# A change to a kernel

A Trainium2 kernel in raw Bass. Each change is traced through the code before it is run; then its result is given, and at the end why.

## The inputs

From the reference program:

~~~python
D_MODEL = 1024
BATCH = 1
SEQ = 1024
DEPTH = 1
EPS = 1e-6
POOL_WINDOWS = (2, 4, 8, 16)
POOL_GROUP = D_MODEL // 8
POOL_WIDTH = len(POOL_WINDOWS) * POOL_GROUP
DIL_PAIRS = ((128, 1), (512, 4), (2048, 16))
DIL_HEADS_PER_GROUP = 4
DIL_HEADS = len(DIL_PAIRS) * DIL_HEADS_PER_GROUP
DIL_HEAD_DIM = 64
DIL_QKV_WIDTH = DIL_HEADS * DIL_HEAD_DIM
DIL_OUT_WIDTH = DIL_HEADS_PER_GROUP * DIL_HEAD_DIM
REL_BUCKETS = 32
REL_MAX_DIST = 2048
SB_HEADS = 4
SB_HEAD_DIM = 128
SB_WIDTH = SB_HEADS * SB_HEAD_DIM
SB_BLOCK = 128
S5_WIDTH = D_MODEL // 2
S5_CH = 16
S5_GROUPS = S5_WIDTH // S5_CH
S5_STATE = 64
FFN_HIDDEN = ((8 * D_MODEL + 3 * 256 - 1) // (3 * 256)) * 256
N_BRANCHES = 4
IN_WIDTH = POOL_WIDTH + 3 * DIL_QKV_WIDTH + 3 * SB_WIDTH + S5_WIDTH
BRANCH_WIDTHS = (POOL_WIDTH, DIL_OUT_WIDTH, SB_WIDTH, S5_WIDTH)
BRANCH_WIDTH = sum(BRANCH_WIDTHS)
DN_HEAD_DIM = 128
DN_WIDTH = D_MODEL // 2
DN_HEADS = DN_WIDTH // DN_HEAD_DIM
SHORT_CONV = 4
GLA_VAL_DIM = 128
def setup_inputs(seed=0):
    out = dict(first_inputs(seed))
    for name, value in second_inputs(seed + 1).items():
        if name != "x":
            out[name + "_2"] = value
    return out
def setup_inputs(seed=0):
    import zlib
    import numpy as np
    out = dict(_drawn_inputs(seed))
    spreads = {}
    factors = {'pool_scale': 3.018,
     's5_a_re': 200.0,
     's5_a_im': 62.72,
     's5_log_dt': 64.0,
     's5_b_re': 64.0,
     's5_b_im': 64.0,
     's5_c_re': 64.0,
     's5_c_im': 64.0,
     'ffn_norm_g': 2.955}
    for name, (base, spread) in spreads.items():
        noise = np.random.default_rng([zlib.crc32(name.encode()), seed]).standard_normal(out[name].shape)
        drawn = base * np.exp(spread * noise) if base else spread * noise
        out[name] = jnp.asarray(drawn.astype(out[name].dtype))
    for name, factor in factors.items():
        out[name] = (out[name] * factor).astype(out[name].dtype)
    return out
~~~

## The kernel

This version passes the check below. Parts that the changes do not touch are left out, as marked.

~~~python
import math
import numpy as np
import concourse.bass as bass
from concourse import mybir
from concourse.alu_op_type import AluOpType as ALU
F32 = mybir.dt.float32
F32R = mybir.dt.float32r
I32 = mybir.dt.int32
ACT = mybir.ActivationFunctionType
AXX = mybir.AxisListType.X
T = 1024
NEG = -1.0e30
# ... lines 13 to 21 left out
for _n, _w in (("attn_g", 8), ("ffn_g", 8), ("fin_g", 8), ("ln0_g", 8), ("ln0_b", 8), ("ln1_g", 8), ("ln1_b", 8),
               ("ln2_g", 8), ("ln2_b", 8), ("pool_s", 4), ("s5_d", 4), ("c", 8), ("b_ada", 48), ("conv", 48),
# ... lines 24 to 77 left out
def weight_plan():
    plan = []
    def tiles(name, fts, kt, k0=0):
        for ft in fts:
            plan.append((name, ft, k0, kt))
    def merge(b, kt, beside=()):
        for ft in range(9):
            if ft < 8 and (b, ft) not in EARLY:
                plan.append(("w_gate", b * 8 + ft, 0, 8))
            if ft == 1:
                plan.extend(("w_in", x, 0, 8) for x in beside)
            if ft:
                plan.append((f"w_br{b}", ft - 1, 0, kt))
# ... lines 91 to 141 left out
TB = 4 * T
SHARED = {
    "parts_hi": "xn_hi gx_hi ys5_hi yp_hi yd_hi ysb_hi mx_hi hn_hi f1_hi ln0_hi ox_hi ln1_hi f2_hi",
    "parts_lo": "xn_lo gx_lo ys5_lo yp_lo yd_lo ysb_lo mx_lo hn_lo f1_lo ln0_lo ox_lo ln1_lo f2_lo",
    "pe_sums": "x_ss f1_ss rfin_ss ln0_s ln0_ss ln1_s ln1_ss ln2_s ln2_ss ln2_total gn_ss unit_ss ada_mm bias_mm pool_mm G_mm",
    "pe_turned": "s5_ut s5_wt s5_yt yd_t dil_vT sb_vT abt_t tok kt_t gl_kT",
    "act_roots": "xn_rstd_ln xn_rstd f1_root_ln f1_root rfin_ln rfin ln0_root_ln ln0_root ln1_root_ln ln1_root ln2_root_ln ln2_root "
                 "gn_root_ln gn_root unit_root_ln unit_root",
    "act_squares": "x_sq sq t1_sq ln0_sq ln1_sq ln2_sq ln2_mu_sq gn_sq unit_sq",
# ... lines 151 to 173 left out
    "proj_dve": "conv unit vt",
# ... lines 175 to 199 left out
    def give(self, kind, *which):
        return self.count(kind, which, 1)
# ... lines 202 to 205 left out
class Counted:
    def then_inc(self, *a):
        return self
# ... lines 209 to 212 left out
    def copy(self, *a, **k):
        return self
    def dma_start(self, *a, **k):
        return self
    def matmul(self, *a, **k):
        return self
    def memset(self, *a, **k):
        return self
# ... lines 221 to 228 left out
    def tensor_copy(self, *a, **k):
        return self
# ... lines 231 to 243 left out
    def wait_ge(self, kind, *which):
        if (kind, which) == (self.own, (0,)):
            return
        name, value = self.signals.at(kind, which)
        if value > self.past.get(name, 0):
            self.e.wait_ge(self.signals.sems[name], value)
            self.past[name] = value
    def step(self):
        self.n += 1
        return self.signals.give(self.own, self.n)
# ... lines 254 to 256 left out
    def next_product(self, name, ft, k0=0):
# ... lines 258 to 261 left out
class Pairs:
    def __init__(self, aps):
        self.aps, self.read_by, self.place = aps, {}, {}
    def take(self, pe, ring, name, *until):
        p = ring[0]
        ring.append(ring.pop(0))
# ... lines 268 to 274 left out
def build(nc, A, out, scr, spill, bsc, hid):
    from contextlib import ExitStack
    ctx = ExitStack()
    with ctx:
        sig = Signals(lambda kind: ctx.enter_context(nc.semaphore(kind)))
        give, land = sig.give, sig.land
        named = [0]
        def mem(name, addr, shape, dt=F32):
            named[0] += 1
            h = nc.alloc_sbuf_tensor_at(f"{name}_{named[0]}", list(shape), dt, offset=addr)
            return h[tuple(slice(None) for _ in shape)]
        def tile(name, addr, dt=F32):
            return mem(name, addr, [128, T], dt)
        PS = ctx.enter_context(nc.psum_tensor("PS", [128, 8, 512], F32))
        banks = [PS[:, i, :] for i in range(8)]
        pairs = [PS[:, 2 * i:2 * i + 2, :].rearrange("p a b -> p (a b)") for i in range(4)]
        psum = Pairs(pairs)
        bank = Pairs(banks)
        base = (nc.sbuf_base + 63) // 64 * 64
        V = mem("V", base, [128, NV])
        ident = mem("ident", base + 1728, [128, 128])
        mod = mem("mod", base + 2240, [128, 48])
        cond = mem("cond", base + 2432, [128, 8])
        comb = mem("comb", base + 2496, [128, 64])
        ones = mem("ones", base + 2752, [128, 128])
        epsc = mem("epsc", base + 3264, [128, 1])
        ring_at = base + 3328
        raws = [mem("raw", ring_at + n * TB, [128, 8, 128]) for n in range(RING)]
        whis = [mem("whi", ring_at + (3 + n) * TB, [128, 8, 128], F32R) for n in range(RING)]
        wlos = [mem("wlo", ring_at + (6 + n) * TB, [128, 8, 128], F32R) for n in range(RING)]
        base0 = ring_at + 9 * TB
        for n in range(5):
            whis.append(mem("khi", base0 + (6 + 2 * n) * TB, [128, 8, 128], F32R))
            wlos.append(mem("klo", base0 + (7 + 2 * n) * TB, [128, 8, 128], F32R))
        XH = [mem("xhi", base0, [128, 8, T], F32R), mem("xlo", base0 + 8 * TB, [128, 8, T], F32R)]
        heap = base0 + 16 * TB
        y_at = heap + 8 * TB
        work_at = heap + 16 * TB
        Y = [mem("yhi", y_at, [128, 4, T], F32R), mem("ylo", y_at + 4 * TB, [128, 4, T], F32R)]
# ... lines 314 to 328 left out
        def weights_hi(act, i):
# ... lines 330 to 333 left out
            act.e.copy(whis[place(i)][:, ks, :], raws[i % RING][:, ks, :]).then_inc(*give("w_hi", i))
# ... lines 335 to 339 left out
        def begin_sp(sp, name, ft, k0=0):
# ... lines 341 to 344 left out
        def begin_act(act, name, ft, k0=0):
# ... lines 346 to 349 left out
        def begin_dve(dve, name, ft, k0=0):
# ... lines 351 to 355 left out
        half = [slice(0, 512), slice(512, 1024)]
# ... lines 357 to 359 left out
        def half_steps(pe, i, ps, xs, hf, order=None, done=True, signal=None):
            s, kt = place(i), PLAN[i][3]
            pe.wait_ge("w_lo", i)
            for at, k in enumerate(order or range(kt)):
                hi, lo, ready = xs[k]
                pe.wait_ge(*ready[hf])
                for n, (w, x) in enumerate(((whis, hi), (whis, lo), (wlos, hi))):
# ... lines 367 to 370 left out
        def product_steps(pe, ring, name, ft, xs, *until, k0=0, order=None):
# ... lines 372 to 377 left out
            for at, k in enumerate(order or range(kt)):
                hi, lo, ready = xs[k]
                pe.wait_ge(*ready)
                for n, (w, x) in enumerate(((whis, hi), (whis, lo), (wlos, hi))):
# ... lines 382 to 390 left out
        def sum_over_partitions(pe, ps, x, first, last, *signal):
            for h in range(2):
                ins = pe.e.matmul(ps[:, h * 512:(h + 1) * 512], ones, x[:, h * 512:(h + 1) * 512], start=first, stop=last)
            if signal:
                ins.then_inc(*give(*signal))
# ... lines 396 to 406 left out
        def hi_of(act, dst, src, *signal):
            act.e.copy(dst, src).then_inc(*give(*signal))
        def lo_of(dve, dst, src, hi, *signal):
            dve.e.tensor_tensor(dst, src, hi.bitcast(F32), ALU.subtract).then_inc(*give(*signal))
# ... lines 411 to 443 left out
        def input_pe(pe):
            total = psum.take(pe, [2], "x_ss", ("xn_rstd_ln", 1))
            pe.wait_ge("c_ones")
            for k in range(8):
                pe.wait_ge("x_sq", k, 0)
                pe.e.matmul(total[:, half[0]], ones, xtmp[k % 3][:, half[0]], start=(k == 0), stop=(k == 7)).then_inc(*give("x_ss", k, 0))
# ... lines 450 to 452 left out
            for k in range(8):
                next(steps[0])
                next(steps[1])
                if 3 <= k < 7:
                    pe.wait_ge("x_add", k - 3)
                    pe.e.matmul(total[:, half[1]], ones, squared[2 * k - 6], start=(k == 3), stop=(k == 6)).then_inc(*give("x_ss", k - 3, 1))
# ... lines 459 to 466 left out
        def input_act(act):
# ... lines 468 to 477 left out
            def high(k, hf):
                act.wait_ge("xn_g", k, hf)
                hi_of(act, XH[0][:, k, half[hf]], xtmp[k % 3][:, half[hf]], "xn_hi", k, hf)
# ... lines 481 to 488 left out
                    square(2 * k, 1)
                    square(2 * k + 1, 1)
            root(1)
            weights_hi(act, 2)
            for k in range(8):
                high(k, 1)
            act.wait_ge("c_vecs")
            act.e.activation(cond, vec("c", 0, 8), ACT.Silu).then_inc(*give("cond"))
        def input_dve(dve):
            dve.e.memset(ones, 1.0).then_inc(*give("c_ones"))
            dve.e.memset(epsc, EPS).then_inc(*give("c_eps"))
            powers = s5_powers(dve)
            next(powers)
            weights_lo(dve, 0)
            def low(k, hf):
                dve.wait_ge("xn_hi", k, hf)
                lo_of(dve, XH[1][:, k, half[hf]], xtmp[k % 3][:, half[hf]], XH[0][:, k, half[hf]], "xn_lo", k, hf)
            for hf in range(2):
                dve.wait_ge("xn_rstd", hf)
# ... lines 508 to 531 left out
        XN = [(hi, lo, ready[1]) for hi, lo, ready in XNH]
# ... lines 533 to 706 left out
        def beside_act(act, slot):
            for kind, p in slot_events(slot, 6, 2):
# ... lines 709 to 711 left out
                else:
                    act.wait_ge("prod", BESIDE0 + p)
                    if name == "w_in":
                        act.e.copy(U[:, ft - 34, :], psum.of(BESIDE0 + p)).then_inc(*give("s5_u", ft - 34))
# ... lines 716 to 831 left out
        def s5_act(act):
            def u_tile(f):
                i = begin_act(act, "w_in", 34 + f)
                act.wait_ge("prod", i)
                act.e.copy(U[:, f, :], psum.of(i)).then_inc(*give("s5_u", f))
# ... lines 837 to 840 left out
            for hf in range(2):
                for gl in range(2):
                    act.wait_ge("s5_kmm", hf)
                    g = slice(16 * hf + gl, 16 * hf + 16, 2)
                    act.e.copy(Ks[:, g, :], psum.of(f"s5k{hf}{gl}")[0:16, :].rearrange("p (a b) -> p a b", a=8)).then_inc(*give("s5_ks", hf, gl))
# ... lines 846 to 851 left out
            for hf in range(2):
                def turned_inputs():
                    for fl in range(2):
# ... lines 855 to 858 left out
                        act.e.copy(work[3 + fl].rearrange("p (g s c) -> p g s c", g=8, s=8),
# ... lines 860 to 862 left out
                        act.e.copy(Ug[:, 8 * fl:8 * fl + 8, :], v8(psum.of(f"s5ut{f}1"))).then_inc(*give("s5_ug", f))
                        beside_act(act, f"ut{hf}{fl}1")
                def turned_weights():
                    for n in range(2):
                        act.wait_ge("s5_wt", hf, n)
                        act.e.copy(WT[n], v8(psum.of(f"s5wt{hf}{n}"))).then_inc(*give("s5_wT", hf, n))
# ... lines 869 to 877 left out
                for fl in range(2):
                    f = 2 * hf + fl
                    act.wait_ge("s5_h", hf, 1)
                    for gl in range(2):
                        act.wait_ge("s5_y", f)
                        act.e.copy(work[fl].rearrange("p (t j g c) -> p g t j c", t=8, j=4, g=2)[:, gl, :, :, :],
                                   psum.of(f"s5y{f}").rearrange("p (g j t c) -> p g t j c", g=2, j=4, t=8)[:, gl, :, :, :]).then_inc(*give("s5_yc", f, gl))
                    beside_act(act, f"y{hf}{fl}")
            for f in range(4):
# ... lines 887 to 889 left out
                hi_of(act, Y[0][:, f, :], U[:, f, :], "gx_hi", f)
# ... lines 891 to 898 left out
            for f in range(4):
                act.wait_ge("glu", f)
                hi_of(act, Y[0][:, f, :], U[:, f, :], "ys5_hi", f)
        def s5_dve(dve):
# ... lines 903 to 1006 left out
            for f in range(4):
                dve.wait_ge("gx_hi", f)
                lo_of(dve, Y[1][:, f, :], U[:, f, :], Y[0][:, f, :], "gx_lo", f)
# ... lines 1010 to 1019 left out
            for f in range(4):
                dve.wait_ge("ys5_hi", f)
                lo_of(dve, Y[1][:, f, :], U[:, f, :], Y[0][:, f, :], "ys5_lo", f)
# ... lines 1023 to 1064 left out
        def cond_pe(pe, j0):
            _, ada = COND[j0]
            for i in range(16):
                yield
                j = j0 + i // 8
                if i % 8 == 7:
# ... lines 1071 to 1074 left out
                    for f in range(8):
                        ins = pe.e.matmul(ps[:, f:f + 1], ada[i // 8][:, f * 128:(f + 1) * 128], ones[:, 0:1], start=True, stop=True)
# ... lines 1077 to 1183 left out
        def early_act(act, gates, into, clear):
            for n, (b, ft) in enumerate(gates):
# ... lines 1186 to 1190 left out
                if (b, ft) in RAW:
                    act.e.copy(into, psum.of(i)).then_inc(*give("gate_raw", b, ft))
# ... lines 1193 to 1242 left out
        def pool_act(act):
            act.wait_ge("merged", 3, 7)
            act.wait_ge("mod", 1)
            for g in range(4):
# ... lines 1247 to 1250 left out
                act.e.copy(psets[g % 2][0][:, PADW:], psum.of(i)).then_inc(*give("pool_u", g))
                if g >= 1:
                    pool_mix_act(act, g - 1)
        def pool_mix_act(act, g):
# ... lines 1255 to 1258 left out
            hi_of(act, Y[0][:, g, :], src[:, PADW:], "yp_hi", g)
# ... lines 1260 to 1288 left out
        def pool_mix_dve(dve, g):
            src = window_tiles(g)[3]
            dve.wait_ge("yp_hi", g)
            lo_of(dve, Y[1][:, g, :], src[:, PADW:], Y[0][:, g, :], "yp_lo", g)
        def pool_rest_sp(sp):
            sp.wait_ge("yp_lo", 3)
        blkm = mem("blk", y_at, [128, 128])
        dbias = mem("dbias", y_at + 512, [128, 4, 256])
        Qs = [mem("Qs", y_at + 4608 + n * 8192, [128, 2, T]) for n in range(2)]
# ... lines 1298 to 1422 left out
        def dil_act(act):
# ... lines 1424 to 1444 left out
            def values(g, blk):
# ... lines 1446 to 1451 left out
                act.e.copy(dP[u % 2][:, :, 0:nk, :], tv[:, :, 0:nk, :]).then_inc(*give("dil_p", u))
            act.wait_ge("merged", 0, 7)
            act.wait_ge("mod", 3)
            for g in range(3):
                if g == 0:
                    drive([queries(0)])
                for n in range(4):
# ... lines 1459 to 1463 left out
                    act.e.copy(o, psum.of(i).rearrange("p (l r) -> p l r", r=DILS[g])).then_inc(*give("dil_k" if n < 2 else "dil_v", g, n % 2))
# ... lines 1465 to 1576 left out
        def combine_act(act):
# ... lines 1578 to 1585 left out
            act.e.copy(sb_first[1], psum.of(i)).then_inc(*give("sb_q0", 1))
# ... lines 1587 to 1591 left out
            act.e.copy(sb_first[2], psum.of(i)).then_inc(*give("sb_q0", 2))
# ... lines 1593 to 1645 left out
        wk_at = [(work_at + 18432 + 4096 * n, work_at + 18432 + 4096 * n + 2048) for n in range(4)]
# ... lines 1647 to 1675 left out
        def sb_pe(pe):
# ... lines 1677 to 1688 left out
            def weights(u):
                cs, n = u["cs"], u["n"]
                _, _, hi, lo = sbwk[n % 4]
# ... lines 1692 to 1697 left out
                if u["kb"] > 0:
                    c = bank.take(pe, col, f"sbc{n}", ("sb_acc", n, 1))
                    pe.e.matmul(c[:, cs], rO, hi[:, cs], start=True, stop=False)
                    pe.e.matmul(c[:, cs], rO, lo[:, cs], start=False, stop=True).then_inc(*give("sb_e", n, 1))
# ... lines 1702 to 1745 left out
        def sb_act(act):
# ... lines 1747 to 1757 left out
            def parts(u):
# ... lines 1759 to 1761 left out
                act.e.copy(hi[:, cs], t2[:, cs]).then_inc(*give("sb_hi", n))
# ... lines 1763 to 1772 left out
            def values(u):
                if u["kb"] == 0:
                    h, qc = u["h"], u["qc"]
                    act.wait_ge("sb_o", u["n"])
                    act.e.copy(Y[0][:, h, qc * 512:qc * 512 + 512], bank.of(f"sbo{h}{qc}")).then_inc(*give("ysb_hi", h, qc))
            def qkv(h):
                for name, ft, fn in (("sb_q", 22, None), ("sb_k", 26, None), ("sb_v", 30, None)):
# ... lines 1780 to 1798 left out
                    if name == "sb_v":
                        act.wait_ge("prod", i)
                        act.wait_ge("sb_vT", h - 1, 1)
                        act.e.copy(sbv, psum.of(i)).then_inc(*give("sb_v", h))
# ... lines 1803 to 1806 left out
            act.e.copy(rU, negU).then_inc(*give("sb_ones", 0))
            act.wait_ge("sb_mo")
            act.e.copy(rO, negO).then_inc(*give("sb_ones", 1))
# ... lines 1810 to 1828 left out
        def sb_pool(pool):
            def mask(t, ds, *signal):
                pool.e.affine_select(out=t[:, ds], in_=t[:, ds], pattern=[[1, 128]], compare_op=ALU.is_gt,
                                     fill=0.0, base=0, channel_multiplier=-1).then_inc(*give(*signal))
# ... lines 1833 to 1844 left out
        def sb_dve(dve):
# ... lines 1846 to 1850 left out
            def parts(u):
                cs, n = u["cs"], u["n"]
                _, t2, hi, lo = sbwk[n % 4]
                dve.wait_ge("sb_hi", n)
                dve.e.tensor_tensor(lo[:, cs], t2[:, cs], hi[:, cs].bitcast(F32), ALU.subtract).then_inc(*give("sb_lo", n))
# ... lines 1856 to 1960 left out
        def out_act(act):
# ... lines 1962 to 1965 left out
            for ft in range(8):
# ... lines 1967 to 1970 left out
                act.e.activation(sq_tmp if ft else sq_acc, X2[:, ft, :], ACT.Square).then_inc(*give("sq", ft))
# ... lines 1972 to 1978 left out
        def out_dve(dve):
# ... lines 1980 to 1982 left out
            def add_square(ft):
                dve.wait_ge("sq", ft)
                dve.wait_ge("sq_add", ft - 1) if ft > 1 else dve.wait_ge("sq", 0)
# ... lines 1986 to 2020 left out
        GSG = [mem("gsg", tmp_at + 4160 * n, [128, T + FPAD]) for n in range(2)]
        GCB = [tile("gcb", tmp_at + 8320 + n * TB) for n in range(2)]
# ... lines 2023 to 2147 left out
        def sum_hi(act, f, j):
# ... lines 2149 to 2154 left out
            act.e.copy(TF[j][0], SUMS[f][SUM_AT[j]]).then_inc(*give("t_hi", f, j))
# ... lines 2156 to 2159 left out
        def seven_pe(pe, f, i):
            a, b = pe.next_product(UP[f], i), pe.next_product(UP[f], 22 + i)
            s12, s34 = pe.next_product(UP[f] + "_s12", i), pe.next_product(UP[f] + "_s34", i)
            def part(unit, at, x, name, read, *signal):
                w, ps = unit % RING, bank.take(pe, fast, (name, f, i), read)
                pe.wait_ge("w_lo", unit)
# ... lines 2166 to 2169 left out
            part(a, 0, B11, "p1", ("sv_p1", f, i), "sv_1", f, i)
            part(a, 4, B21, "p2", ("sv_c11", f, i), "prod", a)
            pe.wait_ge("t_lo", f, 4)
            part(b, 4, TF[4], "p4", ("sv_c21", f, i), "prod", b)
            pe.wait_ge("t_lo", f, 1)
            part(s12, 0, TF[1], "p5", ("sv_p5", f, i), "sv_5", f, i)
            part(s12, 4, TF[2], "p6", ("sv_u2", f, i), "prod", s12)
            part(s34, 0, TF[3], "p7", ("sv_u3", f, i), "sv_7", f, i)
            part(s34, 4, B22, "p3", ("sv_c12", f, i), "prod", s34)
        def p1_act(act, f, i):
# ... lines 2180 to 2187 left out
            act.e.copy(P1, bank.of(("p1", f, i))).then_inc(*give("sv_p1", f, i))
        def p5_act(act, f, i):
# ... lines 2190 to 2192 left out
            act.e.copy(P5, bank.of(("p5", f, i))).then_inc(*give("sv_p5", f, i))
# ... lines 2194 to 2221 left out
        def hidden_hi(act, f, i, src):
# ... lines 2223 to 2231 left out
            hi_of(act, HS[i % 2][0], src, f"f{f}_hi", i)
        def hidden_lo(dve, f, i, src):
# ... lines 2234 to 2236 left out
            lo_of(dve, HS[i % 2][1], src, HS[i % 2][0], f"f{f}_lo", i)
# ... lines 2238 to 2250 left out
        def ffn1_pe(pe):
            for i in range(PLAIN[0]):
                product(pe, dense, "w_up", i, HN, ("f1_gate", i))
                if i == 0:
                    ps = psum.take(pe, dense, "f1_ss", ("f1_root_ln",))
                    pe.wait_ge("sq_add", 7)
                    sum_over_partitions(pe, ps, sq_acc, True, True, "f1_ss")
# ... lines 2258 to 2432 left out
        def down_half(pe, f, ft, hf, hs, inside=None):
# ... lines 2434 to 2440 left out
            steps = half_steps(pe, i, ps, [(hi, lo, (ready, ready)) for hi, lo, ready in hs], hf, signal=again)
# ... lines 2442 to 2451 left out
        def ffn2_act(act):
# ... lines 2453 to 2459 left out
            for n, (i, v) in enumerate(plain):
                act.wait_ge("prod", j)
                raw = psum.of(j)
# ... lines 2463 to 2469 left out
                act.e.copy(GSG[v][:, FPAD:], raw).then_inc(*give("f2_raw", v, i))
# ... lines 2471 to 2514 left out
        def ffn2_dve(dve):
            def conv(v, i):
                ft, raw, dst = 22 * v + i, GSG[v], GCB[v]
                dve.wait_ge("f2_tap", v, i)
                dve.e.scalar_tensor_tensor(dst, raw[:, 1:T + 1], vec("fconv", 44 + ft), dst, ALU.mult, ALU.add).then_inc(*dve.step())
                dve.wait_ge(*dve.last)
                dve.e.scalar_tensor_tensor(dst, raw[:, 0:T], vec("fconv", ft), dst, ALU.mult, ALU.add).then_inc(*give("f2_conv", v, i))
# ... lines 2522 to 2533 left out
            for n, (i, v) in enumerate(plain):
# ... lines 2535 to 2538 left out
                conv(v, i)
# ... lines 2540 to 2546 left out
            for i in range(PLAIN[1], 22):
# ... lines 2548 to 2550 left out
                else:
                    conv(0, i - 1)
                conv(1, i - 1)
# ... lines 2554 to 2561 left out
            for c, k0, n in PARTS[:LAST]:
                for ft in range(8):
                    j = begin_dve(dve, "w_down2", ft, k0)
                    if c == 0 and ft == 0:
                        conv(0, 21)
                        conv(1, 21)
# ... lines 2568 to 2594 left out
        HX = [(hi, lo, ready[1]) for hi, lo, ready in HX1]
        HX2 = [(XH[0][:, k, :], XH[1][:, k, :], (("ln1_lo", k, 0), ("ln1_lo", k, 1))) for k in range(8)]
        WHOLE2 = [(hi, lo, ready[1]) for hi, lo, ready in HX2]
        sm = tile("sm", y_at)
        ltmp = [None] + [[tile("ltmp", at + n * TB) for n in range(4)] for at in (y_at + 6 * TB, base0)]
        lmu = [None] + [tile("lmu", at) for at in (y_at + 4 * TB, tmp_at + 8320 + 3 * TB)]
        lrstd = [None] + [tile("lrstd", at) for at in (y_at + 5 * TB, base0 + 5 * TB)]
        sum1 = tile("sum1", y_at + 14656 + 9 * TB)
# ... lines 2603 to 2612 left out
        def ln_sum_pe(pe, ln, hf, total, ready):
            ps = bank.take(pe, [6], f"{ln}_s{hf}", (f"{ln}_mu", hf))
            pe.wait_ge(*ready, hf)
            pe.e.matmul(ps, ones, total[:, half[hf]], start=True, stop=True).then_inc(*give(f"{ln}_s", hf))
        def ln_square(ln, k, hf):
            return ltmp[int(ln[2])][k % 4][:, half[hf if hf else k // 4]]
        def ln_square_pe(pe, ln, k, hf):
# ... lines 2620 to 2622 left out
            pe.e.matmul(bank.of(f"{ln}_ss{hf}"), ones, ln_square(ln, k, hf), start=(k == 0), stop=(k == 7)).then_inc(*give(f"{ln}_ss", k, hf))
        def ln_total_pe(pe, ln):
            ps = bank.take(pe, [7], f"{ln}_ss0", (f"{ln}_root_ln", 0))
            pe.wait_ge(f"{ln}_add", 7)
            pe.e.matmul(ps, ones, ln_square(ln, 0, 0), start=True, stop=True).then_inc(*give(f"{ln}_ss", 7, 0))
# ... lines 2628 to 2657 left out
        def ln_last_act(act, ln, k, hf, X):
# ... lines 2659 to 2668 left out
            hi_of(act, XH[0][:, k, half[hf]], modulated(k, hf), f"{ln}_hi", k, hf)
        def ln_lo_dve(dve, ln, k, hf):
            dve.wait_ge(f"{ln}_hi", k, hf)
            lo_of(dve, XH[1][:, k, half[hf]], modulated(k, hf), XH[0][:, k, half[hf]], f"{ln}_lo", k, hf)
# ... lines 2673 to 2698 left out
        L0 = [between[2:9], [mem("l0", y_at + TB + n * TB // 2, [128, 512]) for n in range(7)]]
        def ln0_sum_pe(pe, hf):
            ps = bank.take(pe, [7], f"ln0_s{hf}", ("ln0_mu", hf))
            pe.wait_ge("t1_sum", 7, hf)
            pe.e.matmul(ps, ones, tail_sum[hf], start=True, stop=True).then_inc(*give("ln0_s", hf))
        def ln0_rfin_pe(pe, hf):
            ps = bank.take(pe, [6], f"rfin{hf}", ("rfin_ln", hf))
            pe.wait_ge("t1_add", 7, hf)
            pe.e.matmul(ps, ones, tail_sq[:, half[hf]], start=True, stop=True).then_inc(*give("rfin_ss", hf))
        ln0_squares = L0[0][0:4] + between[9:13]
        def ln0_total_pe(pe):
            ps = bank.take(pe, [7], "ln0_ss0", ("ln0_w", 0))
            pe.wait_ge("ln0_add", 7)
            pe.e.matmul(ps, ones, ln0_squares[0], start=True, stop=True).then_inc(*give("ln0_ss", 7, 0))
# ... lines 2713 to 2716 left out
        def ln0_square_pe(pe, k, hf):
# ... lines 2718 to 2720 left out
            pe.e.matmul(bank.of(f"ln0_ss{hf}"), ones, L0[hf][k % 4], start=(k == 0), stop=(k == 7)).then_inc(*give("ln0_ss", k, hf))
# ... lines 2722 to 2734 left out
        def ln0_last_act(act, k, hf):
# ... lines 2736 to 2743 left out
            hi_of(act, XH[0][:, k, half[hf]], t, "ln0_hi", k, hf)
# ... lines 2745 to 2769 left out
        def ln0_lo_dve(dve, k, hf):
            dve.wait_ge("ln0_hi", k, hf)
            lo_of(dve, XH[1][:, k, half[hf]], L0[hf][k % 4], XH[0][:, k, half[hf]], "ln0_lo", k, hf)
# ... lines 2773 to 2831 left out
        upper = mem("upper", y_at + 2 * TB, [128, 128])
        mS = mem("mS", y_at + 8704, [128, 128])
        mT = mem("mT", y_at + 9216, [128, 128])
        lev = mem("lev", y_at + 9728, [128, 896])
        abt = mem("abt", y_at + 13312, [128, 8, 8])
        beta, la, t1_, gl, G, nG, eG, kl = (mem("g", y_at + 13568 + 128 * n, [128, 8, 4]) for n in range(8))
        Gb = t1_
        na = mem("na", y_at + 14592, [128, 4])
        fl = lambda z: z.rearrange("p a b -> p (a b)")
        ft_at = y_at + 14656
        FQ = mem("FT", ft_at, [128, 4, 2, T])
        FT = [[FQ[:, h, n, :] for n in range(2)] for h in range(4)]
        mG = mem("mG", ft_at + 10 * TB, [128, 128])
# ... lines 2845 to 2857 stand in the diff
                WK_USES += [("z", ft, (f"away{ft - 12}", 0))]
            elif kind == "gv":
                WK_USES += [("v", ft, ("tok", ft))]
# ... lines 2861 to 2866 stand in the diff
                eng.wait_ge(*WK_USES[n - 4][2])
        def proj_dst(ft):
            h = ft % 4
            return FT[h][0] if ft < 4 else FT[h][1] if ft < 8 else work_tile("v", ft)
        GQ = [tile("gq", at_ft(4)), tile("gq", at_ft(0))]
        GK = [tile("gk", at_ft(5)), tile("gk", at_ft(1))]
# ... lines 2873 to 2880 left out
        gbl, gel = ([mem("gbl", wk_at + 4 * TB + 128 * hp + 64 * n, [128, 16]) for hp in range(2)] for n in range(2))
# ... lines 2882 to 2886 left out
        G_STEPS = ("gate", "sum", "exp", "kd", "kT", "at", "st0", "st1", "o", "sq", "root", "d", "parts")
# ... lines 2888 to 2893 left out
        def away_landed(eng, hp):
            if hp:
                for n in range(2):
                    eng.wait_ge(f"away{4 + n}", "lo")
                    eng.wait_ge(f"away{8 + n}", "hi")
        def gla_pe(pe, hp, step):
# ... lines 2900 to 2953 left out
            elif step == "root":
                for hh, ring in enumerate(([3], dense)):
# ... lines 2956 to 2958 left out
                    sum_over_partitions(pe, ps, GR[hp][hh], True, True, "gn_ss", f, 0)
        def gla_act(act, hp, step):
# ... lines 2961 to 2981 left out
            elif step == "kT":
# ... lines 2983 to 2986 left out
                act.e.copy(kdt[hp].rearrange("p a b -> p (a b)"), psum.of(f"glk{hp}")).then_inc(*give("gl_kdt", hp))
            elif step == "o":
                for hh in range(2):
                    act.wait_ge("gl_o", hp, hh)
                    act.wait_ge("gl_kd", hp, 1)
                    act.e.copy(GO[hp][hh], psum.of(f"glo{hp}{hh}")).then_inc(*give("gl_oc", hp, hh))
            elif step == "sq":
# ... lines 2994 to 3002 left out
            elif step == "parts":
                for hh in range(2):
                    f = 4 + 2 * hp + hh
                    act.wait_ge("gn_d", f, 0)
                    hi_of(act, GHI[hp][hh], GO[hp][hh], "ox_hi", f, 0)
        def gla_dve(dve, hp, step):
# ... lines 3009 to 3063 left out
            elif step == "sq":
# ... lines 3065 to 3075 left out
            elif step == "parts":
                for hh in range(2):
                    f = 4 + 2 * hp + hh
                    dve.wait_ge("ox_hi", f, 0)
                    lo_of(dve, GLO[hp][hh], GO[hp][hh], GHI[hp][hh], "ox_lo", f, 0)
# ... lines 3081 to 3083 left out
        PARK_OF = [("unit", 0), ("unit", 4), ("unit", 1), ("unit", 5), ("vt", 8), ("vt", 9)]
        def store_heads(sp, hp):
            for hh in range(2):
                n = 2 * hp + hh
                sp.wait_ge("ox_lo", 4 + n, 0)
                sp.e.dma_start(spill[:, 12 + n, :], GLO[hp][hh].bitcast(F32)).then_inc(*land(f"away{4 + n}", "lo"))
# ... lines 3090 to 3093 left out
        def proj_sp(sp):
            puts = iter(range(8))
            for slot, (kind, ft) in enumerate(PROJ):
# ... lines 3097 to 3107 left out
                if kind == "z":
                    sp.wait_ge("z_out", ft)
                    sp.e.dma_start(spill[:, 8 + ft - 12, :], work_tile("z", ft)).then_inc(*land(f"away{ft - 12}", 0))
# ... lines 3111 to 3132 left out
            sp.wait_ge("away6", "lo")
            unparked(sp, 5)
        def proj_pe(pe):
            later = []
            def projected():
                todo = later[:]
                del later[:]
                for f in todo:
                    f()
            def gates():
                ps = psum.take(pe, dense, "abt", ("abt", 1))
                pe.wait_ge("sm")
                transposed(pe, ps, sm, 8, "abt_t")
                later.append(lambda: later.append(decays))
            def decays():
                ps = psum.take(pe, dense, "G", ("G", 1))
                pe.wait_ge("la")
                pe.wait_ge("c_upper")
                pe.e.matmul(ps[:, 0:32], upper, fl(la), start=True, stop=True).then_inc(*give("G_mm", 0))
                ps = psum.take(pe, dense, "gl", ("gl",), ("kl_sum",))
# ... lines 3153 to 3160 stand in the diff
                transposed(pe, ps, work_tile("v", ft), 8, "tok", ft)
            UNTIL = {"small": "sm", "q": "raw2", "k": "raw2", "v": "raw2", "z": "z_out", "gq": "gqk", "gk": "gqk", "gv": "v_raw", "gz": "z_out"}
            until = [("sm",) if kind == "small" else (UNTIL[kind], ft) for kind, ft in PROJ]
            first = []
            norm = ln0_second_pe(pe)
            for n in range(3):
                first.append(opened(pe, dense, "w_in2", PROJ[n][1], until[n]))
# ... lines 3168 to 3172 left out
            for slot, (kind, ft) in enumerate(PROJ):
# ... lines 3174 to 3181 left out
                elif slot in ST1_IN:
                    dense.append(dense.pop(0))
# ... lines 3184 to 3186 left out
                    dense.append(dense.pop(0))
# ... lines 3188 to 3192 left out
                if kind in ("q", "k"):
                    later.append(lambda ft=ft: unit(ft))
                elif kind in ("v", "gv"):
                    later.append(lambda ft=ft: token(ft))
            for f in later:
                f()
        def proj_act(act):
            later = []
# ... lines 3201 to 3207 left out
            def projected(slot):
                todo = later[:]
                del later[:]
# ... lines 3211 to 3214 left out
            def gates():
# ... lines 3216 to 3225 left out
                later.append(lambda: later.append(decays))
# ... lines 3227 to 3236 left out
            def conv(i, ft):
                work_free(act, "raw", ft)
                act.wait_ge("prod", i)
                act.e.copy(work_tile("raw", ft), psum.of(i)).then_inc(*give("raw2", ft))
                projected(slot)
                act.wait_ge("conv", ft)
                act.e.activation(proj_dst(ft), proj_dst(ft), ACT.Silu).then_inc(*give("conv_silu", ft))
            def unit(ft):
# ... lines 3245 to 3250 stand in the diff
                    inverse_root(act, work_tile("sq", ft), psum.of(f"u{ft}"), 1, ("unit_root", ft), tables=False)
                later.append(rest)
            first = [begin_act(act, "w_in2", PROJ[0][1])]
            ln0_second_act(act)
            for slot, (kind, ft) in enumerate(PROJ):
                i = first[slot] if slot < 3 else begin_act(act, "w_in2", ft)
                if slot < 2:
                    first.append(begin_act(act, "w_in2", PROJ[slot + 1][1]))
                gla_steps(act, gla_act, slot)
                if kind == "small":
                    act.wait_ge("prod", i)
                    act.e.copy(sm, psum.of(i)).then_inc(*give("sm"))
                    later.append(gates)
                elif kind in ("q", "k", "v"):
                    conv(i, ft)
                    if kind != "v":
                        unit(ft)
                elif kind == "z":
                    work_free(act, "z", ft)
                    act.wait_ge("prod", i)
                    act.e.activation(work_tile("z", ft), psum.of(i), ACT.Silu).then_inc(*give("z_out", ft))
                    projected(slot)
                elif kind == "gv":
                    work_free(act, "v", ft)
                    act.wait_ge("prod", i)
                    act.e.copy(work_tile("v", ft), psum.of(i)).then_inc(*give("v_raw", ft))
# ... lines 3277 to 3290 left out
        def proj_dve(dve):
            later = []
            def projected():
                todo = later[:]
                del later[:]
                for f in todo:
                    f()
            def gates():
                dve.wait_ge("abt_t")
# ... lines 3300 to 3312 left out
                later.append(lambda: later.append(decays))
# ... lines 3314 to 3324 left out
            def conv(ft):
                projected()
                r, dst = work_tile("raw", ft), proj_dst(ft)
                w = [vec("conv", 12 * j + ft) for j in range(4)]
                if ft >= 8:
                    work_free(dve, "v", ft)
                elif ft % 4 >= 2:
                    dve.wait_ge("gl_oc", 0, 1)
                    dve.wait_ge("away9", "hi")
                dve.wait_ge("raw2", ft)
                dve.e.tensor_scalar(dst, r, w[3], None, ALU.mult).then_inc(*dve.step())
                for j in (1, 2, 3):
# ... lines 3337 to 3342 stand in the diff
                dve.e.scalar_tensor_tensor(dst, dst, 128.0 ** -0.5 if ft < 4 else 1.0, work_tile("sq", ft), ALU.mult, ALU.mult).then_inc(*give("unit", ft))
            def token(ft):
                dve.wait_ge("tok", ft)
                if ft < 16:
                    h = ft - 8
                    if h < 2:
                        dve.wait_ge(f"lane{h}", "spill")
                    else:
                        dve.wait_ge("away8", "hi")
                        dve.wait_ge("gl_S", 0, 14, 1)
                    dve.wait_ge("beta")
                    dve.e.tensor_tensor(VT[h], psum.of(f"tok{ft}").rearrange("p (a b) -> p a b", a=8),
                                        beta[:, :, h].unsqueeze(2).to_broadcast([128, 8, 128]), ALU.mult).then_inc(*give("vt", ft))
                else:
                    hp, x = (ft - 20) // 2, ft % 2
                    if hp:
                        dve.wait_ge("lane2", "park")
                        dve.wait_ge("lane3", "park")
                    dve.e.tensor_copy(GV[hp][:, :, 128 * x:128 * x + 128], psum.of(f"tok{ft}").rearrange("p (a b) -> p a b", a=8)).then_inc(*give("vt", ft))
            begin_dve(dve, "w_in2", PROJ[0][1])
            ln0_second_dve(dve)
            for slot, (kind, ft) in enumerate(PROJ):
                if slot < 2:
                    begin_dve(dve, "w_in2", PROJ[slot + 1][1])
                elif slot > 2:
                    begin_dve(dve, "w_in2", ft)
                gla_steps(dve, gla_dve, slot)
                if kind == "small":
# ... lines 3371 to 3377 stand in the diff
                        later.append(lambda ft=ft: token(ft))
            projected()
        area = [base0 + 4 * n * TB for n in range(4)]
        Z, AT = (mem(n, area[a], [128, 8, 512]) for n, a in (("Z", 0), ("AT", 2)))
        WB = []
        for n in range(4):
            x = area[1 + 2 * (n // 2)] + (n % 2) * 2 * TB
            WB.append([mem("wb", x + j * TB // 2, [128, 512]) for j in range(4)])
# ... lines 3386 to 3405 left out
        def prep_pe(pe, ring, b, wb):
# ... lines 3407 to 3416 left out
            for n, (c, h) in enumerate(PREP[b]):
                cc = slice(128 * c, 128 * c + 128)
                kx, qx = FT[h][1], FT[h][0]
                pe.wait_ge("unit", 4 + h)
                pe.wait_ge("unit", h)
# ... lines 3422 to 3460 left out
        def prep_act(act, b, wb):
# ... lines 3462 to 3475 left out
            for l in range(1, 7):
                act.wait_ge("pp_zT", b, l)
                act.wait_ge("pp_tx", b, l - 1) if l > 1 else act.wait_ge("pp_m", b)
                act.e.copy(Tm[:, EVEN], bank.of(f"b3{b}{l}")[:, EVEN]).then_inc(*give("pp_tm", b, l))
# ... lines 3480 to 3482 left out
                act.e.copy(next_place(inverse_at(b, l + 1, wb), l, 0), runs(inverse_at(b, l, wb)[:, EVEN], l)).then_inc(*give("pp_ec", b, l))
# ... lines 3484 to 3503 left out
        def prep_dve(dve, b, wb, before):
# ... lines 3505 to 3535 left out
            for w, part in enumerate((EVEN, ODD)):
                ins = dve.e.tensor_tensor(by_pairs(Z[:, b, part], 4), by_pairs2(bank.of(f"bt{b}"), 4)[:, :, :, w, :], i4[:, :, :, w, :], ALU.add)
# ... lines 3538 to 3557 left out
        small = [mem("small", y_at + n * TB // 8, [128, 128]) for n in range(16)] + [mem("small", at_g(0) + n * TB // 8, [128, 128]) for n in range(4)]
# ... lines 3559 to 3568 left out
        def delta_sp(sp):
# ... lines 3570 to 3577 left out
            for n in range(4):
                sp.wait_ge("pp_z", (3, 7)[n // 2], 6)
                sp.wait_ge("pp_ec", (3, 7)[n // 2], 6)
                sp.wait_ge(f"away{4 + n}", "lo")
# ... lines 3582 to 3584 left out
        def norm_pe(pe, ring, f, hf):
            ps = bank.take(pe, ring, f"gn{f}{hf}", ("gn_root_ln", f, hf))
            pe.wait_ge("gn_sq", f, hf)
            pe.e.matmul(ps, ones, nrm[f][hf], start=True, stop=True).then_inc(*give("gn_ss", f, hf))
# ... lines 3589 to 3595 left out
        def head_hi(act, f, hf):
            act.wait_ge("gn_d", f, hf)
            act.wait_ge("rc_o", 7 if hf else 5, 3)
            hi_of(act, XH[0][:, f, half[hf]], od_half(f, hf), "ox_hi", f, hf)
# ... lines 3600 to 3609 left out
        def head_lo(dve, f, hf):
            dve.wait_ge("ox_hi", f, hf)
            lo_of(dve, XH[1][:, f, half[hf]], od_half(f, hf), XH[0][:, f, half[hf]], "ox_lo", f, hf)
# ... lines 3613 to 3651 left out
        def chunk_act(act):
            for c in range(8):
                yield
                for h in range(4):
# ... lines 3656 to 3658 left out
                    act.e.copy(vn[h][c % 2], banks[4 + h][:, 128:256]).then_inc(*give("vn", c, h))
                yield
                for h in range(4):
# ... lines 3662 to 3664 left out
                    act.e.copy(OD[h][:, chunk(c)], banks[4 + h][:, 384:512]).then_inc(*give("od", c, h))
# ... lines 3666 to 3701 left out
        def delta_pe(pe):
# ... lines 3703 to 3705 left out
            def rest(s):
                if s == 19:
                    ring[:] = [p for p in ring if p < 4]
                if s in KT_AT:
# ... lines 3710 to 3713 left out
                    pe.wait_ge("unit", 4 + h)
# ... lines 3715 to 3722 left out
                if s in (46, 48):
# ... lines 3724 to 3728 left out
                    begun.append(half_steps(pe, i, ps, OX, 0, order=O_ORDER))
# ... lines 3730 to 3771 left out
        def delta_dve(dve):
            def rest(s):
                if s in KT_AT:
                    h = KT_AT[s]
                    for x in range(2):
                        dve.wait_ge("kt_t", h, x)
                        dve.wait_ge("kl")
                        dve.wait_ge("away7", "lo")
# ... lines 3780 to 3922 left out
        def ln2_pe(pe):
# ... lines 3924 to 3926 left out
            pe.e.matmul(s, ones, rest, start=True, stop=False).then_inc(*give("ln2_total", 0))
            pe.wait_ge("ln2_c", 7, 1)
            pe.e.matmul(s, ones, X1[:, 7, half[1]], start=False, stop=True).then_inc(*give("ln2_s", 2))
            ss = bank.take(pe, [7], "ln2_ss1", ("ln2_var",))
            pe.wait_ge("ln2_sum", 6)
            pe.e.matmul(ss, ones, total, start=True, stop=False).then_inc(*give("ln2_total", 1))
            pe.wait_ge("ln2_sq", 7, 1)
            pe.e.matmul(ss, ones, ln2_square(7), start=False, stop=True).then_inc(*give("ln2_ss", 7, 1))
# ... lines 3935 to 4057 left out
def layouts(i):
# ... lines 4059 to 4092 left out
    v = {"attn_g": cols(a["attn_norm_g"]), "ffn_g": cols(a["ffn_norm_g"]), "fin_g": cols(a["final_norm_g"]),
# ... lines 4094 to 4096 left out
         "conv": a["dn_conv_2"][0].reshape(48, 128).T, "dn_g": cols(a["dn_norm_g_2"]), "gla_bg": cols(a["gla_b_gate_2"]),
# ... lines 4098 to 4119 left out
~~~

## The check

Each version is built for the chip and then run in the instruction-level simulator with its race detector on. The run must end, and the outputs must be finite and agree with the reference within bounds. A version can fail by a data race, a semaphore race, a deadlock, NaN or inf, wrong values, a read of memory that it has not written, or a refusal by the build. The simulator fills memory that was never written with NaN and refuses most reads of bytes that still belong to an earlier tile.

## Change 1, to the kernel above

~~~diff
--- before.py
+++ after.py
@@ -2845,13 +2845,15 @@
         g2 = mem("g2", ft_at + 10 * TB + 512, [128, 256])
         wk_at = ft_at + 10 * TB + 1536
         wk = [tile("wk", wk_at + n * TB) for n in range(4)]
+        wkr = [tile("wkr", wk_at + n * TB, F32R) for n in range(4)]
+        ones_r = mem("onesr", y_at, [128, 128], F32R)
         VT = [mem("VT", heap + n * TB, [128, 8, 128]) for n in range(4)]
         O0 = PLAN.index(("w_o", 0, 0, 8))
         at_heap, at_ft, at_g, at_a = (lambda n: heap + n * TB), (lambda n: ft_at + n * TB), (lambda n: ft_at + (8 + n) * TB), y_at + TB
         WK_USES = []
         for kind, ft in PROJ:
             if kind in ("q", "k"):
-                WK_USES += [("raw", ft, ("conv", ft)), ("sq", ft, ("unit", ft))]
+                WK_USES += [("raw", ft, ("unit_ss", ft)), ("sq", ft, ("unit", ft))]
             elif kind == "v":
                 WK_USES += [("v", ft, ("tok", ft)), ("raw", ft, ("conv", ft))]
             elif kind == "z":
@@ -2861,6 +2863,8 @@
         WK_AT = {u[0:2]: n for n, u in enumerate(WK_USES)}
         def work_tile(kind, ft):
             return wk[WK_AT[kind, ft] % 4]
+        def work_part(kind, ft):
+            return wkr[WK_AT[kind, ft] % 4]
         def work_free(eng, kind, ft):
             n = WK_AT[kind, ft]
             if n >= 4:
@@ -3153,8 +3157,12 @@
                 pe.e.matmul(ps[:, 0:32], ones, fl(la), start=True, stop=True).then_inc(*give("G_mm", 1))
             def unit(ft):
                 ps = psum.take(pe, dense, f"u{ft}", ("unit_root_ln", ft))
-                pe.wait_ge("unit_sq", ft)
-                sum_over_partitions(pe, ps, work_tile("sq", ft), True, True, "unit_ss", ft)
+                pe.wait_ge("unit_lo", ft)
+                pe.wait_ge("unit_ones")
+                for h in range(2):
+                    for part in ("raw", "sq"):
+                        ins = pe.e.matmul(ps[:, half[h]], ones_r, work_part(part, ft)[:, half[h]], start=(part == "raw"), stop=(part == "sq"))
+                ins.then_inc(*give("unit_ss", ft))
             def token(ft):
                 ps = psum.take(pe, dense, f"tok{ft}", ("vt", ft))
                 pe.wait_ge("v_raw", ft) if ft >= 16 else pe.wait_ge("conv_silu", ft)
@@ -3245,6 +3253,11 @@
                 work_free(act, "sq", ft)
                 act.wait_ge("conv_silu", ft)
                 act.e.activation(work_tile("sq", ft), proj_dst(ft), ACT.Square).then_inc(*give("unit_sq", ft))
+                act.wait_ge("abt_t")
+                if ft == 0:
+                    act.e.copy(ones_r, ones).then_inc(*give("unit_ones"))
+                act.wait_ge("unit_sq", ft)
+                hi_of(act, work_part("raw", ft), work_tile("sq", ft), "unit_hi", ft)
                 def rest():
                     act.e.preload_act_table_set("natural_log_exp_and_others")
                     act.wait_ge("unit_ss", ft)
@@ -3337,6 +3350,10 @@
                     dve.wait_ge(*dve.last)
                     ins = dve.e.scalar_tensor_tensor(dst[:, j:], r[:, 0:T - j], w[3 - j], dst[:, j:], ALU.mult, ALU.add)
                     ins.then_inc(*(give("conv", ft) if j == 3 else dve.step()))
+            def unit_low(ft):
+                lo = work_part("sq", ft)
+                dve.wait_ge("unit_hi", ft)
+                lo_of(dve, lo, work_tile("sq", ft), work_part("raw", ft), "unit_lo", ft)
             def unit(ft):
                 dve.wait_ge("unit_root", ft)
                 dst = proj_dst(ft)
@@ -3371,7 +3388,7 @@
                     later.append(gates)
                 elif kind in ("q", "k", "v"):
                     conv(ft)
-                    later.append((lambda ft=ft: token(ft)) if kind == "v" else (lambda ft=ft: unit(ft)))
+                    later.append((lambda ft=ft: token(ft)) if kind == "v" else (lambda ft=ft: (unit_low(ft), unit(ft))))
                 else:
                     projected()
                     if kind == "gv":
~~~

### Trace

**1. Hunks.**
- a) `wkr` gives F32R names to the four `wk` tiles. `ones_r` is a new [128,128] F32R tile at `y_at`.
- b) The release of a q/k `raw` slot moves from `("conv", ft)` to `("unit_ss", ft)`.
- c) `work_part` is an accessor into `wkr`.
- d) PE `unit` becomes four F32R matmuls per ft, over parts `raw` and `sq`, into pair `u{ft}`. It waits on `unit_lo` and `unit_ones`.
- e) ACT `unit` gains a wait on `abt_t`, one copy `ones` → `ones_r` at ft 0, a wait on `unit_sq`, and a hi copy into `raw`.
- f) DVE gains `unit_low`, which writes lo over `sq`.
- g) The DVE deferred item becomes `(unit_low(ft), unit(ft))`.

**2. Accumulation flags in d).** For h=0, part `raw` has start=True, stop=False, and part `sq` has start=False, stop=True. For h=1 the same holds in the pair's other bank. Each half is 512 fp32, which is one 2 KiB bank, so h=1's start clears only its own bank. The increment sits on the last matmul, and the Trainium skill says matmuls complete in program order. One `unit_ss` per ft therefore covers all four.

**3. Operands.** `ones_r` is [128,128] F32R and the moving operand is [128,512] F32R, both in SBUF. ACT writes hi through an F32R destination and DVE writes lo through one, the same builders used for `XH`. `hi.bitcast(F32)` is inside `lo_of`. No dtype clash is seen.

**4. Is `raw` free when hi overwrites it?** `raw` is read by the DVE taps, whose j=3 tap gives `conv`. ACT `conv` has `act.wait_ge("conv", ft)` before Silu, and `unit(ft)` follows on the same engine. DVE is finished with `raw`, so that line closes the WAR.

**5. Is the `sq` chain ordered?** ACT Square gives `unit_sq`. The added `act.wait_ge("unit_sq", ft)` covers the same-engine read before hi. DVE waits on `unit_hi`, then computes sq = sq − hi in place, element for element, and gives `unit_lo`. PE waits on `unit_lo`. ACT's `rest` waits on `unit_ss` before `inverse_root` writes `sq` again, and DVE `unit` waits on `unit_root`. Every link has a semaphore.

**6. Slot reuse after b).** Suppose two q/k entries open the ring: raw n=0, sq n=1, raw n=2, sq n=3. The next raw, n=4, waits on `unit_ss` of n=0's ft. PE reads hi from `raw` until that count, so the longer hold matches the new reader. Does the later hold block ACT? At least one later slot lies between n=0 and n=4. If that slot is a `conv` or a `z`, its `projected(slot)` runs `rest` for the first ft, which already waits on the same `unit_ss`. In those cases the new release adds no cycle.

**7. Could g) deadlock?** PE `unit(ft)` used to wait on ACT's Square from ft's own slot. It now waits on DVE work deferred to the next slot, after `begin_dve` and `gla_steps(dve, gla_dve, slot)`. DVE `unit_low` needs only `unit_hi`, which ACT gives in ft's slot. Should DVE's GLA step in the next slot wait for a PE GLA step issued after PE's `projected()`, a cycle would form. PE's order inside the slot is in left-out lines (3174 to 3192), so this stays open and is not claimed. ACT's wait on `abt_t` needs only PE `gates`, which needs `sm`. With `small` ahead of the first q, that resolves.

**8. Who owns the bytes of `ones_r`?** `ones_r` is at `y_at`, 512 bytes per partition. `sm = tile("sm", y_at)` is [128,1024] F32 at the same address. The copy therefore replaces `sm[:, 0:128]`, the first 128 tokens on every partition, with 1.0. The guard is `act.wait_ge("abt_t")`, given by `transposed(pe, ps, sm, 8, "abt_t")`. It orders the write after the eight transposes. Is that the last reader of `sm`?

**9. Readers of `sm`.** The printed layout lets other buffers start only at `y_at + TB` (`at_a` base y_at + TB; `upper` at y_at + 2·TB; L0 at y_at + TB). All of `sm`'s TB is kept clear through this phase. The transposed result goes to `abt = mem("abt", ..., [128, 8, 8])`, which holds eight values per token and so carries only the delta heads' beta and decay. `g2` is [128, 256], 128 columns for each `hp`. It has the shape of a zero-padded second-stage weight for a low-rank gate whose first stage would be other rows of the `small` product. `gla_bg` is a gate bias, and `G_STEPS` opens with `"gate"` for each `hp`. PE `gates` and the printed part of `decays` do not use `g2`. The natural consumer is the `"gate"` step of `gla_pe`, with `sm` as the moving operand. That line is left out, so this is inferred from the layout.

**10. When does that gate run against ft 0?** `GQ[0]` is at `at_ft(4)`, which is FT[2][0], and `GQ[1]` is at `at_ft(0)`, which is FT[0][0], the destination of q0. `PARK_OF` starts with `("unit", 0)`, and DVE `conv` for `ft % 4 >= 2` waits on `gl_oc, 0, 1`. So heads 0 and 1 are projected beside GLA hp 0 and then parked, and hp 1 uses FT[0] afterwards. The hp 1 gate would therefore come after `unit(0)`, and so after the `ones_r` copy.

**11. Race or value?** PE waits on `unit_ones` in `unit(0)`. A later PE read of `sm` on the same queue is ordered behind the copy, so for hp 1 no detector fires. The read returns 1.0 in columns 0..127 instead of the low-rank activations. The gate of the first 128 tokens becomes a column sum of `g2` plus bias: finite, but wrong, and the state of later chunks follows from it. For hp 0 the outcome depends on left-out slots: a gate read before the copy that no ACT wait on it or on later PE work covers would be a race, and one after it the same wrong data.

**12. Later users of `y_at`.** `small` tiles start there in the delta phase. The printed `prep_pe` waits on `unit`, which follows `unit_ss`, and later writers fed by PE results come after the `ones_r` reads. No new fault appears there.

**13. Weighing.** The split of the squares, its flags and its slot holds are sound on the printed lines. The weak place is `ones_r` over `sm`, guarded only by `abt_t`, while the layout points to `sm` staying live for the GLA gates. The most probable outcome is finite wrong values. A PE/DVE cycle through `unit_lo` and a race on the hp 0 gate rank below it. A pass remains possible if `sm` has no reader after the transposes.

Verdict before the run: it gives wrong values (chance of passing: 36 in 100).

### Result

The version read memory that it had not written, or went out of bounds.

~~~text
RuntimeError: Attempt to read data for sbuf tensor sm_249_297 (id: 254) accessed memory that's potentially conflicting with
  - onesr_295_343 (line 284, 
~~~

## Trying a fix

Steps 8 to 11 found this fault. `sm_249_297` is `sm` and `onesr_295_343` is the new `ones_r`, both starting at `y_at`; a read of `sm` follows the copy. The message is cut after line 284. A repair must give `ones_r` bytes that no tile owns.

~~~diff
--- before.py
+++ after.py
@@ -2847,5 +2847,5 @@
         wk = [tile("wk", wk_at + n * TB) for n in range(4)]
         wkr = [tile("wkr", wk_at + n * TB, F32R) for n in range(4)]
-        ones_r = mem("onesr", y_at, [128, 128], F32R)
+        ones_r = mem("onesr", base + 3296, [128, 1], F32R)
         VT = [mem("VT", heap + n * TB, [128, 8, 128]) for n in range(4)]
         O0 = PLAN.index(("w_o", 0, 0, 8))
@@ -3162,5 +3162,5 @@
                 for h in range(2):
                     for part in ("raw", "sq"):
-                        ins = pe.e.matmul(ps[:, half[h]], ones_r, work_part(part, ft)[:, half[h]], start=(part == "raw"), stop=(part == "sq"))
+                        ins = pe.e.matmul(ps[:, half[h]], ones_r.to_broadcast([128, 128]), work_part(part, ft)[:, half[h]], start=(part == "raw"), stop=(part == "sq"))
                 ins.then_inc(*give("unit_ss", ft))
             def token(ft):
@@ -3256,5 +3256,5 @@
                 act.wait_ge("abt_t")
                 if ft == 0:
-                    act.e.copy(ones_r, ones).then_inc(*give("unit_ones"))
+                    act.e.copy(ones_r, ones[:, 0:1]).then_inc(*give("unit_ones"))
                 act.wait_ge("unit_sq", ft)
                 hi_of(act, work_part("raw", ft), work_tile("sq", ft), "unit_hi", ft)
~~~

`epsc` ends at `base + 3268` and the ring starts at `base + 3328`, so four bytes at `base + 3296` touch no printed tile and `sm` stays whole. The column is repeated 128 times by a zero step. The main risk is a build that refuses such a stationary F32R operand; a left-out user of the gap, or a later fault that the first one hid, weighs less. Chance of passing: 60 in 100.

The patched version passed the check.

The pass confirms that `ones_r` over `sm` was the fault; the patched version was not run on a chip. It cures the fault and keeps the split of the squares. The kept `act.wait_ge("abt_t")` no longer protects `ones_r`. "A repair must give `ones_r` bytes that no tile owns" is too strict: bytes of a tile past its last reader would also do, if nothing writes them again before the last read of `ones_r`. Steps 8 to 10 found the overwrite; step 11 predicted wrong values and not the refusal.

## Why change 1 failed

The rule comes from the check's statement: most reads are refused when their bytes now belong to another tile, whatever values they hold. Before the change no printed line wrote to `y_at` between the product copy into `sm` and its last reader, and `ones` kept its own bytes at `base + 2752`. The wait on `abt_t` covers only the eight transposes, so the refused reader is likely another one, such as the GLA gate matmul in left-out lines.

On a chip (not run) the copy would overwrite `sm[:, 0:128]` with 1.0, and any later reader that needs those values would compute wrong numbers. The code settles that harm if the reader follows the copy, as the message indicates; the reader itself is not printed.

The trace in hindsight. Steps 8 to 10 found the place. Step 11 went wrong in the kind of failure: "The read returns 1.0 in columns 0..127" treated two overlapping `mem` names as plain memory. The check's own text says the simulator refuses most reads of bytes that still belong to an earlier tile, and the late read through `sm` was refused before any value was compared. Step 13's "The most probable outcome is finite wrong values" and the verdict rest on step 11 and are wrong with it. The printed lines `tile("sm", y_at)` and `mem("onesr", y_at, ...)` together with that rule were enough to choose between the two, once a reader after the copy is assumed, as the trace did.

Step 9 also overstated: lines such as `blkm = mem("blk", y_at, [128, 128])` and `small` start at `y_at` too, in other phases, so "lets other buffers start only at `y_at + TB`" holds at most for this phase. The cycle left open in step 7 did not need a repair: the patched version keeps `unit_low` and its waits, and its run ended.

To carry over. When a change places a new tile on the address of an existing one, find the old tile's last reader and not merely the one the new wait covers; under this check most later reads through the old name are refused as another tile's bytes before wrong values can appear.
